# A change to a kernel

A Trainium2 kernel in raw Bass. Each change is traced through the code before it is run; then its result is given, and at the end why.

## The inputs

From the reference program:

~~~python
D_MODEL = 1024
BATCH = 1
SEQ = 512
DEPTH = 1
DEC_BATCH = 8
DEC_SEQ = 16
PAST_LEN = 256
CHUNK = 64
N_MEM = 256
N_XHEADS = 4
XHEAD_DIM = D_MODEL // N_XHEADS
D_CONV = 512
CONV_WIDTH = 31
CONV_BUF = CONV_WIDTH - 1
D_RWKV = 1024
RWKV_HEAD = 64
RWKV_HEADS = D_RWKV // RWKV_HEAD
D_DECAY_LORA = 64
D_AAA_LORA = 64
D_GATE_LORA = 128
N_BRANCH = 2
D_FF = -(-8 * D_MODEL // (3 * 256)) * 256
EPS_RMS = 1e-6
EPS_LN = 1e-5
EPS_GN = RWKV_HEAD * 1e-5
D_SHIFT = 3 * D_RWKV + D_DECAY_LORA + D_AAA_LORA + D_GATE_LORA
OFF_RWKV = 2 * D_CONV
OFF_GATE = OFF_RWKV + D_SHIFT
D_IN = OFF_GATE + N_BRANCH * D_MODEL
kernel_name = "gated_conformer_rwkv7_stream_step"
~~~

The reference program's inputs, by name, type and shape:

~~~text
x_prompt: float32 [1, 512, 1024]
x_sample: float32 [8, 16, 1024]
cache_mem_k: float32 [1, 8, 256, 4, 256]
cache_mem_v: float32 [1, 8, 256, 4, 256]
state_conv: float32 [1, 8, 30, 512]
state_shift: float32 [1, 8, 1, 3328]
state_wkv: float32 [1, 8, 16, 64, 64]
mem_prompt: float32 [1, 256, 1024]
g_norm_mix: float32 [1, 1024]
w_in: float32 [1, 1024, 6400]
mu_shift: float32 [1, 3328]
w_dw: float32 [1, 31, 512]
b_dw: float32 [1, 512]
ln_conv_g: float32 [1, 512]
ln_conv_b: float32 [1, 512]
w_o_conv: float32 [1, 512, 1024]
w0: float32 [1, 1024]
w_up: float32 [1, 64, 1024]
a0: float32 [1, 1024]
a_up: float32 [1, 64, 1024]
g_up: float32 [1, 128, 1024]
k_k: float32 [1, 1024]
k_a: float32 [1, 1024]
r_k: float32 [1, 16, 64]
ln_x_g: float32 [1, 1024]
ln_x_b: float32 [1, 1024]
w_o_rwkv: float32 [1, 1024, 1024]
w_out: float32 [1, 1024, 1024]
g_norm_x: float32 [1, 1024]
g_mem: float32 [1, 1024]
w_q_x: float32 [1, 1024, 1024]
w_k_mem: float32 [1, 1024, 1024]
w_v_mem: float32 [1, 1024, 1024]
w_o_x: float32 [1, 1024, 1024]
g_norm_ffn: float32 [1, 1024]
w_ffn_gate: float32 [1, 1024, 2816]
w_ffn_up: float32 [1, 1024, 2816]
w_ffn_down: float32 [1, 2816, 1024]
g_norm_final: float32 [1024]
~~~

## The kernel

This version passes the check below. Parts that the changes do not touch are left out, as marked.

~~~python
from contextlib import ExitStack, nullcontext
import concourse.bass as bass
import numpy as np
from concourse import mybir
F32 = mybir.dt.float32
F32R = mybir.dt.float32r
ALU = mybir.AluOpType
ACT = mybir.ActivationFunctionType
AX = mybir.AxisListType
P = 128
D = 1024
DT = D // P
SEQ = 512
NS = 8
TS = 16
NT = SEQ + NS * TS
HALF = NT // 2
DC = 512
CT = DC // P
TAPS = 31
BUF = TAPS - 1
NMEM = 256
XH = 4
HEADS = 16
# ... lines 25 to 31 left out
UW = (BUF + SEQ) + NS * (BUF + TS)
PW = (1 + SEQ) + NS * (1 + TS)
# ... lines 34 to 51 left out
SLOTS, _n = {}, 0
# ... lines 53 to 55 left out
    SLOTS[_name] = (_n, _w)
    _n += _w
NSLOT = _n
def program(nc, io):
    ctx = ExitStack()
    with ctx:
        base = -(-nc.sbuf_base // 32) * 32
        def at(name, offset, shape, dt=F32):
            return nc.alloc_sbuf_tensor_at(name, shape, dt, offset=base + offset)
        def sem(name):
            return ctx.enter_context(nc.semaphore(name))
        KB = 1024
        raw = [at(f"raw{s}", s * 4 * KB, [P, D]) for s in range(2)]
        whi = [at(f"whi{s}", (2 + s) * 4 * KB, [P, 8, P], F32R) for s in range(2)]
        wlo = [at(f"wlo{s}", (4 + s) * 4 * KB, [P, 8, P], F32R) for s in range(2)]
# ... lines 71 to 77 left out
        T20 = 4 * DT * NT
        A_O, K_O, V_O, B_O, M_O = o, o + 2 * T20, o + 3 * T20, o + 4 * T20, o + 5 * T20
        W_O = M_O + 3 * 2560 + 512
        ar = at("ar", A_O, [P, DT, 2, NT])
        kt = at("kt", K_O, [P, DT, NT])
        vt = at("vt", V_O, [P, DT, NT])
        bt = at("bt", B_O, [P, DT, NT])
        lora = at("lora", M_O, [P, NT])
# ... lines 86 to 88 left out
        xnh = at("xnh", B_O, [P, DT, NT], F32R)
        xnl = at("xnl", W_O, [P, DT, NT], F32R)
        up = at("up", W_O + T20, [P, CT, UW])
        acc = at("acc", W_O + T20 + 4 * CT * UW, [P, CT, NT])
        o = W_O + T20 + 4 * CT * UW + 4 * CT * NT
        pr = [at(f"pr{s}", o + s * 2624, [P, PW]) for s in range(2)]
        tmp = [at(f"tmp{s}", o + (2 + s) * 2624, [P, PW]) for s in range(2)]
# ... lines 96 to 98 left out
        assert o <= 212800, o
        xin = at("xin", K_O, [P, DT, NT])
        x0h = at("x0h", A_O, [P, DT, NT], F32R)
        x0l = at("x0l", A_O + T20, [P, DT, NT], F32R)
        sq = [at(f"sq{s}", V_O + s * 2560, [P, NT]) for s in range(2)]
        std = at("std", V_O + 5120, [P, NT])
# ... lines 105 to 121 stand in the diff
            n = 4 * int(np.prod(width))
            o += n
            return at(name, o - n, [P, *width])
        scb, sck, x2, bkd, vtd, sd = [None] * 6, [None] * 2, [None] * 2, [None] * 2, [None] * 2, [None] * 2
        for s in range(3):
            scb[s] = stacked(f"scb{s}", 8, 128)
# ... lines 128 to 211 left out
        ps = [ctx.enter_context(nc.psum_tensor(f"ps{i}", [P, 1024], F32)) for i in range(4)]
        CUT = 512 - HALF
        def span(t, n=NT):
            return t[:, CUT:CUT + NT] if n == NT else t[:, 0:n]
        def cut(t, h, n=NT):
            return t[:, CUT + h * HALF:CUT + (h + 1) * HALF] if n == NT else t[:, 0:n]
        def bank(g, b):
            return ps[2 * g + b // 2][:, 512 * (b % 2):512 * (b % 2) + 512]
        def const(name):
            c = CCOL[name]
            return cst[:, c:c + dict(CONSTS)[name]]
        def v1(name, k):
            if isinstance(k, int):
                return vec[:, VCOL[name] + k:VCOL[name] + k + 1]
            return vec[:, bass.ds(k + VCOL[name], 1)]
        def eps(i):
            return cst[:, CCOL["eps"] + i:CCOL["eps"] + i + 1]
        def row(a):
            return a.rearrange("p a n -> p (a n)")
        def tile_of(a, k, part=None):
            ks = slice(k, k + 1) if isinstance(k, int) else bass.ds(k, 1)
            return row(a[:, ks, :] if part is None else a[:, ks, part, :])
# ... lines 234 to 246 left out
        S = {n: sem(n) for n in names}
        raw_in = [sem(f"raw_in{s}") for s in range(2)]
        block_in = [sem(f"block_in{s}") for s in range(2)]
        mem_raw_in = [sem(f"mem_raw_in{s}") for s in range(4)]
        psum_free = [sem(f"psum_free{s}") for s in range(2)]
        g2_out = [sem(f"g2_out{s}") for s in range(2)]
        m1_out = [sem(f"m1_out{s}") for s in range(2)]
# ... lines 254 to 258 left out
        def load_memory_slots(sp):
            for m in range(MK + 2, MQ + 1):
                n = m - MK
                if n >= 4:
                    sp.wait_ge(S["w_lo"], m - 3)
                sp.dma_start(raw4[n % 4][:], io["slots"][m]).then_inc(mem_raw_in[n % 4], 16)
            sp.wait_ge(S["w_lo"], MQ - 2)
            sp.dma_start(raw[1][:], io["slots"][MQ + 1]).then_inc(raw_in[1], 16)
        def memory_hi(act, m):
            n = m - MK
            if n < 2:
                act.wait_ge(raw_in[m % 2], 16 * (m // 2) + 16)
            else:
                act.wait_ge(mem_raw_in[n % 4], 16 * ((n - 2) // 4) + 16)
            act.wait_ge(S["mm_done"], m + 1)
            nc.scalar.activation(whi[m % 2][:].rearrange("p a b -> p (a b)"), raw4[n % 4][:], ACT.Copy).then_inc(S["w_hi"], 1)
        def memory_lo(dve, m):
            dve.wait_ge(S["w_hi"], m + 1)
            dve.wait_ge(S["w_lo"], m)
            nc.vector.tensor_tensor(wlo[m % 2][:].rearrange("p a b -> p (a b)"), raw4[(m - MK) % 4][:],
                                    whi[m % 2][:].rearrange("p a b -> p (a b)").bitcast(F32), ALU.subtract).then_inc(S["w_lo"], 1)
        def load_slots(sp, lo, hi):
            with sp.Fori(0, (hi - lo) // 2) as i:
                for s in range(2):
                    if lo > 0:
# ... lines 284 to 289 stand in the diff
            act.wait_ge(raw_in[s], 16 * i + 16 * (m // 2 - elsewhere) + 16)
            if not first:
                act.wait_ge(S["mm_done"], 2 * i + (m + 1))
            nc.scalar.activation(whi[s][:].rearrange("p a b -> p (a b)"), raw[s][:], ACT.Copy).then_inc(S["w_hi"], 1)
        def await_(pool, s, value):
            pool.wait_ge(s, value)
            pool.sem_inc(S["pool_waits"], 1)
        def lo_part(eng, i, m, on=nc.gpsimd):
            s = m % 2
            eng.wait_ge(S["w_hi"], 2 * i + (m + 1))
            on.tensor_tensor(wlo[s][:].rearrange("p a b -> p (a b)"), raw[s][:],
                                    whi[s][:].rearrange("p a b -> p (a b)").bitcast(F32), ALU.subtract).then_inc(S["w_lo"], 1)
        def dense(pe, stage, hi, lo, k_tiles=DT, n=NT, part=None, split=None, inside=None):
            n0, cnt = SLOTS[stage]
            if part:
                n0, cnt = n0 + part[0], part[1]
            nh = 2 if n == NT else 1
            w = n // nh
            with pe.Fori(0, cnt // 2) as i:
                for s in range(2):
                    pe.wait_ge(S["w_lo"], 2 * i + (n0 + s + 1))
                    pe.wait_ge(psum_free[s], i + (n0 // 2 + 1))
                    for k in range(k_tiles):
                        if inside:
                            inside(s, k)
                        if split and s == 0:
                            pe.wait_ge(S[split[0]], split[1] + k + 1)
                        for q, (a, b) in enumerate(((whi[s], lo), (whi[s], hi), (wlo[s], hi))):
                            for h in range(nh):
                                last = nc.tensor.matmul(cut(ps[s], h, n), a[:, k, :], b[:, k, h * w:(h + 1) * w],
                                                        start=(k == 0 and q == 0), stop=(k == k_tiles - 1 and q == 2))
                    last.then_inc(S["mm_done"], 1)
        def stats_act(act, q, src, bufs, n=NT, loaded=None):
# ... lines 323 to 334 left out
        def norm_act(act, q, src, xh, bufs, n=NT, loaded=None):
# ... lines 336 to 364 left out
        def normed_tile(dve, q, k, s, src, gname, bufs, n=NT):
# ... lines 366 to 369 left out
        def norm_dve(dve, q, src, gname, bufs, n=NT):
# ... lines 371 to 638 left out
        def rec_act(act):
# ... lines 640 to 664 left out
            def inverse_in(c):
# ... lines 666 to 668 left out
                for q in range(4):
                    nc.scalar.activation(x2[c % 2][:, :, :, 16 * q:16 * q + 16], xd[c % 4][:].rearrange("p t n c -> p n t c"), ACT.Copy,
                                         scale=cst[:, CCOL["stream"] + q:CCOL["stream"] + q + 1]).then_inc(S["x_made"], 1)
# ... lines 672 to 703 left out
        def rec_dve(dve):
# ... lines 705 to 735 left out
            def diagonal_blocks(a, stride, off, size):
                first = a[:, 0:1, off:off + 1]
# ... lines 738 to 751 left out
            def inverse_level(m, size):
# ... lines 753 to 758 left out
                part = half_prod[:, 0:8 * size].rearrange("p (b i c) -> p b i c", b=8 // size, i=size)
# ... lines 760 to 894 left out
        def _(sp):
# ... lines 896 to 904 left out
            for j in range(CT):
                sp.dma_start(streams(up[:, j, :], BUF + SEQ, BUF + TS, 0, BUF), io["conv_in"][:, j, :, :])\
                    .then_inc(S["history_in"], 16)
            load_slots(sp, 4, SLOTS["gate"][0])
            sp.wait_ge(S["u_ready"], CT + 1)
            for s in range(2):
                sp.wait_ge(psum_free[s], CT + 1)
            sp.wait_ge(S["history_in"], 16 * CT)
# ... lines 913 to 928 stand in the diff
                sp.dma_start(smk[half, 2, :], io["consts"][half, CCOL["ident"] + 64 * h:CCOL["ident"] + 64 * h + 64])\
                    .then_inc(S["mask_in"], 16)
            rec_sp(sp)
            sp.wait_ge(S["bk_made"], 2 * NCH)
            for i in range(2):
                for h, half in enumerate((EVEN, ODD)):
                    for b in range(4):
                        sp.dma_start(ssd[i][half, :, b, :], io["ssd"][i][half, :, b, 64 * h:64 * h + 64]).then_inc(S["states_in"], 16)
            sp.wait_ge(S["s_new"], 2 * NCH)
            sp.dma_start(io["wkv_p"], sd[NCH % 2][:]).then_inc(S["stored"], 16)
# ... lines 939 to 942 left out
            for r in (0, 32):
                sp.dma_start(erows[r:r + 16, :], io["erow"]).then_inc(S["gup_in"], 16)
# ... lines 945 to 987 left out
            sp.wait_ge(S["stored"], 16 * (2 * CT + 2))
            sp.wait_ge(S["ns_out"], 32)
        @block.scalar
        def _(act):
# ... lines 992 to 995 left out
            for k in range(DT):
                act.wait_ge(S["x0_ready"], k + 1)
                nc.scalar.activation(x0h[:, k, :], xnf[k % 2][:], ACT.Copy).then_inc(S["x0h_ready"], 1)
# ... lines 999 to 1001 left out
                nc.scalar.activation(sq[k % 2][:], xin[:, k, :], ACT.Square).then_inc(S["sq_ready"], 1)
# ... lines 1003 to 1005 left out
            nc.scalar.activation(std[:], span(ps[2]), ACT.Sqrt, bias=eps(0)).then_inc(S["std_ready"], 1)
            for i in range(cnt // 2):
                if i:
                    hi_part(act, i, n0 + 1)
                hi_part(act, i, n0 + 2)
                act.wait_ge(psum_free[1], i + 2)
                nc.scalar.activation(tmp[0][:, 0:NT], tmp[1][:, 0:NT], ACT.Tanh, scale=0.5).then_inc(S["glu_gate"], 1)
                for k in (2 * i, 2 * i + 1):
                    high_tile(act, 0, k, k % 2, xnh, n_bufs)
            n0 = SLOTS["rkv"][0]
            with act.Fori(0, SHT // 2) as i:
                for s in range(2):
                    hi_part(act, i, n0 + s + 1)
                    act.wait_ge(S["mm_done"], 2 * i + (n0 + s + 3))
                    act.wait_ge(S["pr_free"], 2 * i + (s + 1))
                    nc.scalar.activation(pr[s][:, 1:1 + SEQ], ps[s][:, CUT:CUT + SEQ], ACT.Copy).then_inc(S["pr_ready"], 1)
                    nc.scalar.activation(streams(pr[s], 1 + SEQ, 1 + TS, 1, TS), by_stream(ps[s][:, CUT + SEQ:CUT + NT]),
                                         ACT.Copy).then_inc(S["pr_ready"], 1)
            act.wait_ge(S["pr_free"], 2 + SHT)
# ... lines 1025 to 1079 stand in the diff
            def by_run(a):
                return ((a[:, 0:SEQ].rearrange("p (b c) -> p b c", c=C), C), (a[:, SEQ:NT].rearrange("p (b c) -> p b c", c=TS), TS))
            def rate_factor(j):
                act.wait_ge(S["tz_ready"], 3 * j + 2)
                if j >= 2:
# ... lines 1085 to 1093 stand in the diff
                nc.scalar.activation(p_e1[s][:], p_L[s][:], ACT.Exp, scale=-DECAY / 2).then_inc(S["e_ready"], 1)
                for (dst, first), (src, _) in zip(by_run(p_m[s]), by_run(p_L[s])):
                    last = nc.scalar.activation(dst[:, :, 1:first], src[:, :, 0:first - 1], ACT.Exp, scale=-DECAY / 2)
# ... lines 1097 to 1105 stand in the diff
            act.wait_ge(S["bonus_ready"], 1)
            act.wait_ge(S["rows_zero"], 1)
            nc.scalar.activation(bon48[0:16, :], span(ps[3])[0:16, :], ACT.Copy).then_inc(S["bonus_in"], 1)
            act.wait_ge(S["prep_dve"], 9 * DT)
            rec_act(act)
            for j in range(DT):
# ... lines 1112 to 1114 left out
                if j >= 2:
                    act.wait_ge(S["square_summed"], j - 1 + 10)
                nc.scalar.activation(psq[j % 2][:], ar[:, j, 1, :], ACT.Square).then_inc(S["square_ready"], 1)
            act.wait_ge(S["var_ready"], 3)
            nc.scalar.activation(dev16[:], span(ps[3])[0:16, :], ACT.Sqrt, scale=1 / 64, bias=eps(2)[0:16, :]).then_inc(S["dev_ready"], 1)
            for j in range(DT):
                act.wait_ge(S["po_ready"], j + 1)
                nc.scalar.activation(yoh[:, j, :], po[j % 2][:], ACT.Copy).then_inc(S["yh_ready"], 1)
            act.wait_ge(S["ns_out"], 32)
            n0 = SLOTS["orwkv"][0]
            for lo, hi in ((0, 2), (2, 4)):
                with act.Fori(lo, hi) as i:
                    for s in range(2):
                        hi_part(act, i, n0 + s + 1)
                        act.wait_ge(S["mg_ready"], 2 * i + (s + 1))
                        nc.scalar.activation(tile_of(mgh, 2 * i + s), po[s][:], ACT.Copy).then_inc(S["mgh_ready"], 1)
# ... lines 1131 to 1142 left out
            for m in range(MK, MQ):
# ... lines 1144 to 1147 left out
                dst, done = ((mkt, S["mk_in"]), (mvt, S["mvt_in"]))[n // DT]
# ... lines 1149 to 1206 left out
            done = 0
# ... lines 1208 to 1225 left out
        def _(dve):
# ... lines 1227 to 1297 left out
            def late_tap(tap):
                for n, (src, dst) in enumerate(zip(windows(LATE, tap), parts(LATE))):
                    dve.wait_ge(S["late_step"], 2 * tap + (n - 1))
                    tap_of(LATE, tap, dst, src).then_inc(S["late_step"], 1)
            for t0, dest in ((0, lambda k: row(ar[:, bass.ds(k, 1), 1, :])), (8, lambda k: row(kt[:, bass.ds(k, 1), :])),
                             (16, lambda k: row(vt[:, bass.ds(k, 1), :])), (24, None)):
                with (dve.Fori(0, 4) if dest else nullcontext(0)) as i:
                    for s in range(2):
# ... lines 1306 to 1315 left out
                        nc.vector.scalar_tensor_tensor(out=by_stream(out[:, SEQ:NT]), in0=streams(tmp[s], 1 + SEQ, 1 + TS, 0, TS),
                                                       scalar=mu, in1=streams(pr[s], 1 + SEQ, 1 + TS, 1, TS),
                                                       op0=ALU.mult, op1=ALU.add).then_inc(S["pr_free"], 1)
# ... lines 1319 to 1321 left out
            n0 = SLOTS["gate"][0]
            with dve.Fori(0, 4) as i:
                for s in range(2):
                    dve.wait_ge(S["w_lo"], 2 * i + (n0 + s + 1))
                    lo_part(dve, i, n0 + s + 1, nc.vector)
# ... lines 1327 to 1330 left out
            dve.wait_ge(S["conv_step"], 6 * TAPS)
            dve.wait_ge(S["late_step"], 2 * TAPS)
            dve.sem_inc(S["conv_done"], 1)
            dve.wait_ge(S["lora_tanh"], 2)
            nc.vector.tensor_scalar(sgd[:], sgd[:], 0.5, 0.5, ALU.mult, ALU.add)
# ... lines 1336 to 1342 stand in the diff
                nc.vector.tensor_tensor(acc[:, j, :], acc[:, j, :], pr[1][:, 0:NT], ALU.mult).then_inc(S["cn_ready"], 1)
                dve.wait_ge(S["cn_ready"], 2 * j + 1)
                nc.vector.tensor_scalar(acc[:, j, :], acc[:, j, :], par[:, 32 + j:33 + j], par[:, 36 + j:37 + j], ALU.mult, ALU.add)\
                    .then_inc(S["cn_ready"], 1)
            def conv_low(j):
                dve.wait_ge(S["ch_ready"], j + 1)
                nc.vector.tensor_tensor(cl[:, j, :], acc[:, j, :], ch[:, j, :].bitcast(F32), ALU.subtract).then_inc(S["cl_ready"], 1)
            for j in range(CT):
# ... lines 1351 to 1377 stand in the diff
                    dve.wait_ge(S["prep_dve"], 9 * j + n)
                def done(ins):
                    ins.then_inc(S["prep_dve"], 1)
                dve.wait_ge(S["tz_ready"], 3 * j + 3)
                if j:
# ... lines 1383 to 1410 stand in the diff
            rec_dve(dve)
            for j in range(DT):
                dve.wait_ge(S["mb_ready"], j + 1)
                nc.vector.tensor_tensor(ar[:, j, 1, :], ar[:, j, 1, :], span(ps[j % 2]), ALU.subtract).then_inc(S["centred"], 1)
            dve.wait_ge(S["dev_ready"], 3)
            nc.vector.reciprocal(rstd16[:], dev16[:]).then_inc(S["inv_ready"], 1)
# ... lines 1417 to 1420 left out
            nc.vector.tensor_tensor(rstd48[32:48, :], rstd16[:], rstd48[0:16, :].bitcast(F32), ALU.subtract).then_inc(S["rl_ready"], 1)
            dve.wait_ge(S["centred"], DT + 4)
            for j in range(DT):
                y = ar[:, j, 1, :]
# ... lines 1425 to 1427 left out
                nc.vector.scalar_tensor_tensor(out=y, in0=y, scalar=v1("ln_x_g", j), in1=span(ps[0]), op0=ALU.mult, op1=ALU.mult)\
# ... lines 1429 to 1432 left out
                nc.vector.tensor_tensor(bv[:], vt[:, j, :], span(ps[1]), ALU.mult).then_inc(S["post_dve"], 1)
# ... lines 1434 to 1440 left out
                nc.vector.tensor_tensor(po[j % 2][:], y, span(ps[2 + j % 2]), ALU.mult).then_inc(S["po_ready"], 1)
# ... lines 1442 to 1463 left out
            def add_residual(stage, bufs=None):
                n0 = SLOTS[stage][0]
                part = (2 * DT + 1) * squared[0] + 1
# ... lines 1467 to 1552 left out
            done = 0
# ... lines 1554 to 1576 left out
        def _(pool):
            for s in range(2):
                nc.gpsimd.memset(pr[s][:, 0:1], 0.0).then_inc(S["pr_zero"], 1)
            nc.gpsimd.memset(lora[0:48, :], 0.0).then_inc(S["pr_zero"], 1)
            await_(pool, S["pr_zero"], 3)
            nc.gpsimd.tensor_copy(bon48[:], lora[0:48, :]).then_inc(S["rows_zero"], 1)
            for i in range(4):
                if i == 2:
                    await_(pool, S["w_lo"], 1)
# ... lines 1586 to 1590 left out
                nc.gpsimd.tensor_tensor(sqp[i % 2][:], sq[0][:], sq[1][:], ALU.add).then_inc(S["sqp_ready"], 1)
# ... lines 1592 to 1597 left out
            with pool.Fori(0, SHT // 2) as i:
                for s in range(2):
                    await_(pool, S["pr_free"], 2 * i + (s + 1))
                    nc.gpsimd.tensor_copy(streams(pr[s], 1 + SEQ, 1 + TS, 0, 1),
                                          shin[:, bass.ds(2 * i + s, 1), :].rearrange("p a (b c) -> p (a b) c", c=1))\
                        .then_inc(S["pad_ready"], 1)
                    lo_part(pool, i, n0 + s + 1)
                    await_(pool, S["pr_ready"], 4 * i + (2 * s + 2))
                    nc.gpsimd.tensor_copy(row(shout[:, bass.ds(2 * i + s, 1), 0:1]), pr[s][:, SEQ:SEQ + 1])
                    nc.gpsimd.tensor_copy(shout[:, bass.ds(2 * i + s, 1), 1:1 + NS].rearrange("p a (b c) -> p (a b) c", c=1),
                                          streams(pr[s], 1 + SEQ, 1 + TS, TS, 1)).then_inc(psum_free[s], 1)
            n0 = SLOTS["gate"][0]
            pool.wait_ge(S["w_lo"], n0 + 9)
            with pool.Fori(0, 4) as i:
                for s in range(2):
                    lo_part(pool, i, n0 + 8 + s + 1)
                    await_(pool, psum_free[s], i + (n0 // 2 + 4 + 2))
                    pool.dma_start(io["g2"][bass.ds(2 * i + s, 1), :, :].rearrange("a p n -> (a p) n"), tmp[s][:, 0:NT])\
                        .then_inc(g2_out[s], 16)
# ... lines 1617 to 1626 stand in the diff
            nc.gpsimd.tensor_copy(rstd48[:], erows[:, 0:NT]).then_inc(S["rows_zero"], 1)
            await_(pool, S["gup_in"], 64)
            nc.gpsimd.tensor_copy(erow48[:], erows[:]).then_inc(S["erow_ready"], 1)
            for j in range(DT):
                await_(pool, S["yh_ready"], j + 1)
                nc.gpsimd.tensor_tensor(yol[:, j, :], po[j % 2][:], yoh[:, j, :].bitcast(F32), ALU.subtract).then_inc(S["yl_ready"], 1)
            n0 = SLOTS["orwkv"][0]
            with pool.Fori(0, 4) as i:
                for s in range(2):
                    lo_part(pool, i, n0 + s + 1)
                    await_(pool, S["mgh_ready"], 2 * i + (s + 1))
                    nc.gpsimd.tensor_tensor(tile_of(mgl, 2 * i + s), po[s][:], tile_of(mgh, 2 * i + s).bitcast(F32), ALU.subtract)\
                        .then_inc(S["mgl_ready"], 1)
            for stage in ("out", "q"):
                n0 = SLOTS[stage][0]
                if stage == "q":
                    pool.wait_ge(S["w_lo"], n0 + 1)
                with pool.Fori(0, 4) as i:
# ... lines 1645 to 1655 left out
            done = 0
            for c, n in enumerate(THIRDS):
                n0 = SLOTS[f"f{c}"][0]
                with pool.Fori(0, n) as i:
                    lo_part(pool, i, n0 + 2)
                    lo_part(pool, i, n0 + 3)
                    await_(pool, S["fhh_ready"], i + (done + 1))
                    nc.gpsimd.tensor_tensor(tile_of(hdl, i), fhd[:], tile_of(hdh, i).bitcast(F32), ALU.subtract).then_inc(S["fhl_ready"], 1)
# ... lines 1664 to 1670 left out
        def _(pe):
            pe.sem_inc(psum_free[0], 1)
            pe.sem_inc(psum_free[1], 1)
            pe.sem_inc(S["mm_done"], 2)
            pe.wait_ge(S["consts_in"], 32)
            def square_sum(s, k):
# ... lines 1677 to 1680 left out
                for h in range(2):
                    last = nc.tensor.matmul(cut(ps[2], h), const("mean_d"), sqp[i % 2][:, h * HALF:(h + 1) * HALF],
                                            start=(i == 0), stop=(i == 3))
                if i < 3:
                    last.then_inc(S["sq_summed"], 2)
                else:
                    last.then_inc(S["ms_ready"], 1)
            dense(pe, "glu", x0h, x0l, part=(0, 2), split=("x0l_ready", 0), inside=square_sum)
            pe.wait_ge(S["ms_ready"], 1)
            pe.sem_inc(S["sq_summed"], 2)
# ... lines 1691 to 1700 stand in the diff
                                                start=(j == 0), stop=(j == CT - 1))
# ... lines 1702 to 1750 stand in the diff
            pe.wait_ge(S["gup_in"], 64)
            pe.wait_ge(S["y_in"], 2 * NCH + 4)
            for j in range(DT):
                if j >= 2:
                    pe.wait_ge(S["centred"], j - 1 + 4)
                for h in range(2):
                    last = nc.tensor.matmul(cut(ps[j % 2], h), hmean[:], ar[:, j, 1, h * HALF:(h + 1) * HALF], start=True, stop=True)
                last.then_inc(S["mb_ready"], 1)
            for j in range(DT):
                pe.wait_ge(S["square_ready"], j + 13)
                head_sum(j, psq[j % 2], S["square_summed"] if j < DT - 1 else S["var_ready"])
            pe.wait_ge(S["rl_ready"], 1)
            pe.wait_ge(S["erow_ready"], 1)
            for j in range(DT):
                cols = slice(P * j, P * j + P)
# ... lines 1766 to 1775 left out
                if j == 1:
                    pe.wait_ge(S["dev_ready"], 3)
# ... lines 1778 to 1786 left out
            nc.tensor.matmul(ps[2][:, 0:NMEM], const("mean_d"), memsum[:], start=True, stop=True).then_inc(S["ms_ready"], 1)
# ... lines 1788 to 1867 left out
            done = 0
            for c, n in enumerate(THIRDS):
                if c == 0:
                    dense(pe, "f0", fnh, fnl, part=(0, 2), split=("xl_ready", 3 * DT),
                          inside=lambda s, k: norm_pe(pe, 3, n3_bufs) if (s, k) == (0, 4) else None)
# ... lines 1873 to 1876 left out
def kernel(**inputs):
# ... lines 1878 to 1904 left out
    consts, wmask, smask, erow, xmask = tables(_np)
# ... lines 1906 to 1923 left out
    io = {k: nc.dram_tensor("in_" + k, v.shape, f32, kind="ExternalInput").ap() for k, v in arrays.items()}
# ... lines 1925 to 1938 left out
def tables(np_):
# ... lines 1940 to 1954 left out
    cols = [(i < j), (i <= j), (i < j) & same, (i <= j) & same]
    cols += [((i // 2 ** L) % 2 == 1) & (j // 2 ** L == i // 2 ** L - 1) for L in range(LEVELS)]
    cols.append(cols[4].T)
    cols = [np_.tile(c, (2, 1)) for c in cols[:4]] + [np_.kron(np_.eye(2), c) for c in cols[4:]]
# ... lines 1959 to 1961 left out
    smask = np_.tile((~start).astype(f)[None], (P, 1))
    erow = head.transpose(2, 1, 0).reshape(HEADS, D)
# ... lines 1964 to 1966 left out
~~~

## The check

Each version is built for the chip and then run in the instruction-level simulator with its race detector on. The run must end, and the outputs must be finite and agree with the reference within bounds. A version can fail by a data race, a semaphore race, a deadlock, NaN or inf, wrong values, a read of memory that it has not written, or a refusal by the build. The simulator fills memory that was never written with NaN and refuses most reads of bytes that still belong to an earlier tile.

## Change 1, to the kernel above

~~~diff
--- before.py
+++ after.py
@@ -105,17 +105,23 @@
         rstd = at("rstd", V_O + 7680, [P, NT])
         sqp = [at(f"sqp{s}", V_O + 15360 + s * 2560, [P, NT]) for s in range(2)]
         xnf = [at(f"xnf{s}", V_O + 10240 + s * 2560, [P, NT]) for s in range(2)]
-        ch = at("ch", W_O, [P, CT, NT], F32R)
-        cl = at("cl", W_O + T20 // 2, [P, CT, NT], F32R)
-        lw = at("lw", W_O + T20, [P, D])
-        erow = at("erow", W_O + T20 + 4096, [16, D])
-        smask = at("smask", W_O + T20 + 8192, [P, NT])
-        slot_o = [W_O + q * 2560 for q in range(8)] + [W_O + T20 + 4 * CT * UW + q * 2560 for q in range(13)]
-        def pair(name):
-            return [at(f"{name}{s}", slot_o.pop(0), [P, NT]) for s in range(2)]
-        p_l, p_L, p_m, p_e1, p_ta, p_kf, p_kk, p_b2, p_rk = [
-            pair(n) for n in ("p_l", "p_L", "p_m", "p_e1", "p_ta", "p_kf", "p_kk", "p_b2", "p_rk")]
-        rn = at("rn", slot_o.pop(0), [16, NT])
+        ch = at("ch", W_O + T20, [P, CT, NT], F32R)
+        cl = at("cl", B_O + T20 // 2, [P, CT, NT], F32R)
+        erow = at("erow", W_O + T20 + 4 * CT * NT, [16, D])
+        acc_o = W_O + T20 + 4 * CT * UW
+        tmp_o = acc_o + 4 * CT * NT + 2 * 2624
+        def slots_at(offset, *names):
+            return [at(n, offset + q * 2560, [P, NT]) for q, n in enumerate(names)]
+        p_kf, p_m = slots_at(W_O, "p_kf0", "p_kf1"), slots_at(W_O + 5120, "p_m0", "p_m1")
+        p_l, p_ta = slots_at(W_O + 10240, "p_l0", "p_l1"), slots_at(W_O + 15360, "p_ta0", "p_ta1")
+        p_L = slots_at(acc_o, "p_L0", "p_L1")
+        p_kk, p_b2 = slots_at(acc_o + 5120, "p_kk", "p_b2")
+        p_e1 = slots_at(tmp_o, "p_e0", "p_e1")
+        p_rk = at("p_rk", tmp_o + 5120, [P, NT])
+        lw = at("lw", tmp_o + 7680, [P, D])
+        smask = at("smask", W_O + 64000, [P, NT])
+        rn = at("rn", W_O + 64000 + 2560, [16, NT])
+        assert tmp_o + 7680 + 4096 <= W_O + 63232
         o = W_O
         def stacked(name, *width):
             nonlocal o
@@ -284,6 +290,17 @@
                         sp.wait_ge(S["w_lo"], 2 * i + (lo + s - 1))
                     sp.dma_start(raw[s][:], io["slots"][bass.ds(2 * i + (lo + s), 1), :, :].rearrange("a p n -> (a p) n"))\
                         .then_inc(raw_in[s], 16)
+        def conv_high(act, m):
+            s = m % 2
+            act.wait_ge(raw_in[s], 16 * (m // 2) + 16)
+            act.wait_ge(S["mm_done"], m + 1)
+            nc.scalar.activation(whi[s][:, 0:CT, :].rearrange("p a b -> p (a b)"), raw[s][:, 0:DC], ACT.Copy).then_inc(S["w_hi"], 1)
+        def conv_low_weight(dve, m):
+            s = m % 2
+            dve.wait_ge(S["w_hi"], m + 1)
+            dve.wait_ge(S["w_lo"], m)
+            nc.vector.tensor_tensor(wlo[s][:, 0:CT, :].rearrange("p a b -> p (a b)"), raw[s][:, 0:DC],
+                                    whi[s][:, 0:CT, :].rearrange("p a b -> p (a b)").bitcast(F32), ALU.subtract).then_inc(S["w_lo"], 1)
         def hi_part(act, i, m, first=False):
             s = m % 2
             elsewhere = len(range(MK + 2 + s, MQ + 1, 2)) if m > MQ else 0
@@ -913,16 +930,15 @@
             for j in range(CT):
                 sp.dma_start(io["conv_p"][:, j, :], up[:, j, SEQ:SEQ + BUF]).then_inc(S["stored"], 16)
                 sp.dma_start(io["conv_s"][:, j, :, :], streams(up[:, j, :], BUF + SEQ, BUF + TS, TS, BUF)).then_inc(S["stored"], 16)
+            sp.dma_start(lw[:], io["lw"]).then_inc(S["lw_in"], 16)
+            sp.dma_start(smask[:], io["smask"]).then_inc(S["lw_in"], 16)
             load_slots(sp, SLOTS["gate"][0], SLOTS["conv"][0])
             for s in range(2):
                 sp.wait_ge(psum_free[s], SLOTS["gate"][0] // 2 + 1)
             sp.dma_start(io["shift_out"], shout[:]).then_inc(S["stored"], 16)
+            sp.wait_ge(S["cs_ready"], CT)
+            sp.dma_start(erow[:], io["erow"]).then_inc(S["lw_in"], 16)
             load_slots(sp, SLOTS["conv"][0], SLOTS["orwkv"][0] + 2)
-            sp.wait_ge(S["cs_ready"], CT)
-            sp.wait_ge(S["stored"], 16 * (2 * CT + 1))
-            sp.dma_start(lw[:], io["lw"]).then_inc(S["lw_in"], 16)
-            sp.dma_start(erow[:], io["erow"]).then_inc(S["lw_in"], 16)
-            sp.dma_start(smask[:], io["smask"]).then_inc(S["lw_in"], 16)
             for h, half in enumerate((EVEN, ODD)):
                 levels = io["wmask"][half, 256:256 + 128 * (LEVELS + 1)].rearrange("p (l c) -> p l c", c=128)
                 sp.dma_start(smk[half, 0:2, :], levels[:, 4:6, 64 * h:64 * h + 64]).then_inc(S["mask_in"], 16)
@@ -1025,55 +1041,59 @@
             nc.scalar.activation(lora[0:64, :], lora[0:64, :], ACT.Tanh).then_inc(S["lora_tanh"], 1)
             nc.scalar.activation(sgd[:], sgd[:], ACT.Tanh, scale=0.5).then_inc(S["lora_tanh"], 1)
             n0 = SLOTS["gate"][0]
-            with act.Fori(0, 4) as i:
-                for s in range(2):
-                    hi_part(act, i, n0 + s + 1)
-                    act.wait_ge(S["mm_done"], 2 * i + (n0 + s + 3))
-                    nc.scalar.activation(row(ar[:, bass.ds(2 * i + s, 1), 0, :]), span(ps[s]),
-                                         ACT.Tanh, scale=0.5).then_inc(psum_free[s], 1)
-            def rwkv_gate(i, first):
-                for s in range(2):
-                    hi_part(act, i, n0 + 8 + s + 1)
-                    act.wait_ge(S["mm_done"], 2 * i + (n0 + 8 + s + 3))
-                    if not first:
-                        act.wait_ge(g2_out[s], 16 * i)
-                    nc.scalar.activation(tmp[s][:, 0:NT], span(ps[s]), ACT.Tanh, scale=0.5).then_inc(psum_free[s], 1)
-            rwkv_gate(0, True)
-            rwkv_gate(1, False)
+            for j in range(DT):
+                hi_part(act, 0, n0 + j + 1)
+                if j >= 2:
+                    act.wait_ge(S["square_summed"], j - 1)
+                nc.scalar.activation(tmp[j % 2][:, 0:NT], kt[:, j, :], ACT.Square, scale=v1("k_k", j)).then_inc(S["square_ready"], 1)
+                act.wait_ge(S["mm_done"], n0 + j + 3)
+                nc.scalar.activation(ar[:, j, 0, :], span(ps[j % 2]), ACT.Tanh, scale=0.5).then_inc(psum_free[j % 2], 1)
+            def rwkv_gate(j):
+                s = j % 2
+                act.wait_ge(S["mm_done"], n0 + 8 + j + 3)
+                if j >= 2:
+                    act.wait_ge(g2_out[s], 16 * (j // 2))
+                nc.scalar.activation(tmp[s][:, 0:NT], span(ps[s]), ACT.Tanh, scale=0.5).then_inc(psum_free[s], 1)
+            def gate_high(j):
+                hi_part(act, 0, n0 + 8 + j)
+            gate_high(1)
+            act.wait_ge(S["var_ready"], 1)
+            nc.scalar.activation(rn[:], span(ps[3])[0:16, :], ACT.Sqrt).then_inc(S["dev_ready"], 1)
             act.wait_ge(S["stored"], 16 * 2 * CT)
             for j in range(CT):
                 act.wait_ge(S["centred"], j + 1)
                 nc.scalar.activation(up[:, j, 0:NT], acc[:, j, :], ACT.Square).then_inc(S["square_ready"], 1)
-            rwkv_gate(2, False)
-            act.wait_ge(S["var_ready"], 1)
+            rwkv_gate(0)
+            gate_high(2)
+            rwkv_gate(1)
+            gate_high(3)
+            act.wait_ge(S["var_ready"], 2)
             nc.scalar.activation(pr[0][:, 0:NT], span(ps[2]), ACT.Sqrt, bias=eps(1)).then_inc(S["dev_ready"], 1)
-            rwkv_gate(3, False)
+            rwkv_gate(2)
+            gate_high(4)
+            rwkv_gate(3)
+            gate_high(5)
             for j in range(CT):
                 act.wait_ge(S["cn_ready"], 2 * j + 2)
                 nc.scalar.activation(up[:, j, 0:NT], acc[:, j, :], ACT.Tanh).then_inc(S["ct_ready"], 1)
+            rwkv_gate(4)
+            gate_high(6)
             for j in range(CT):
                 act.wait_ge(S["cs_ready"], j + 1)
                 nc.scalar.activation(ch[:, j, :], acc[:, j, :], ACT.Copy).then_inc(S["ch_ready"], 1)
-            for s in range(2):
-                act.wait_ge(g2_out[s], 64)
-            n0 = SLOTS["conv"][0]
-            with act.Fori(0, 4) as i:
-                for s in range(2):
-                    hi_part(act, i, n0 + s + 1)
-                    act.wait_ge(S["square_summed"], 2 * i + (s + 2))
-                    nc.scalar.activation(tmp[s][:, 0:NT], tile_of(kt, 2 * i + s), ACT.Square, scale=v1("k_k", 2 * i + s))\
-                        .then_inc(S["square_ready"], 1)
-            act.wait_ge(S["var_ready"], 2)
-            nc.scalar.activation(rn[:], span(ps[3])[0:16, :], ACT.Sqrt).then_inc(S["dev_ready"], 1)
-            act.wait_ge(m1_out[0], 64)
-            act.wait_ge(m1_out[1], 64)
-            act.wait_ge(S["lw_in"], 48)
+            rwkv_gate(5)
+            gate_high(7)
+            rwkv_gate(6)
+            conv_high(act, SLOTS["conv"][0])
+            rwkv_gate(7)
+            conv_high(act, SLOTS["conv"][0] + 1)
             def low_rank(j):
                 s = j % 2
-                act.wait_ge(S["z_ready"], j + 1)
+                act.wait_ge(S["z_ready"], 2 * j + 1)
                 if j >= 2:
                     act.wait_ge(S["prep_dve"], 9 * (j - 2) + 4)
                 nc.scalar.activation(p_l[s][:], span(ps[0]), ACT.Tanh, scale=0.5, bias=par[:, j:j + 1]).then_inc(S["tz_ready"], 1)
+                act.wait_ge(S["z_ready"], 2 * j + 2)
                 nc.scalar.activation(p_ta[s][:], span(ps[1]), ACT.Tanh, scale=0.5, bias=par[:, 8 + j:9 + j]).then_inc(S["tz_ready"], 1)
                 act.wait_ge(S["tz_ready"], 3 * j + 1)
                 nc.scalar.activation(p_l[s][:], p_l[s][:], ACT.Identity, bias=eps(3)).then_inc(S["tz_ready"], 1)
@@ -1085,9 +1105,12 @@
                     act.wait_ge(S["prep_dve"], 9 * (j - 2) + 8)
                 nc.scalar.activation(p_kf[j % 2][:], p_ta[j % 2][:], ACT.Identity, scale=par[:, 16 + j:17 + j], bias=par[:, 24 + j:25 + j])\
                     .then_inc(S["kf_ready"], 1)
+            c0 = SLOTS["conv"][0]
             act.wait_ge(S["params"], 4)
             low_rank(0)
             rate_factor(0)
+            for s in range(2):
+                act.wait_ge(g2_out[s], 64)
             for j in range(DT):
                 s = j % 2
                 act.wait_ge(S["prep_dve"], 9 * j + 1)
@@ -1097,9 +1120,15 @@
                 last.then_inc(S["e_ready"], 1)
                 act.wait_ge(S["e_ready"], 4 * j + 2)
                 nc.scalar.activation(p_L[s][:], p_L[s][:], ACT.Exp, scale=DECAY / 2).then_inc(S["e_ready"], 1)
+                if j < 3:
+                    conv_high(act, c0 + 2 * j + 2)
+                elif j == 3:
+                    hi_part(act, 0, c0 + DT)
                 if j + 1 < DT:
                     low_rank(j + 1)
                     rate_factor(j + 1)
+                if j < 3:
+                    conv_high(act, c0 + 2 * j + 3)
                 act.wait_ge(S["e_ready"], 4 * j + 3)
                 nc.scalar.activation(wcum[:, j, 0:NCH], p_e1[s][:, C - 1:SEQ:C], ACT.Copy)
                 nc.scalar.activation(wcum[:, j, NCH:NCH + NS], p_e1[s][:, SEQ + TS - 1:NT:TS], ACT.Copy).then_inc(S["e_ready"], 1)
@@ -1336,7 +1365,10 @@
             dve.wait_ge(S["cmean_ready"], 1)
             for j in range(CT):
                 nc.vector.tensor_tensor(acc[:, j, :], acc[:, j, :], span(ps[3]), ALU.subtract).then_inc(S["centred"], 1)
-            dve.wait_ge(S["dev_ready"], 1)
+            nc.vector.tensor_scalar(rn[:], rn[:], 1e-12, None, ALU.max).then_inc(S["rn_ready"], 1)
+            dve.wait_ge(S["rn_ready"], 1)
+            nc.vector.reciprocal(rn[:], rn[:]).then_inc(S["rn_ready"], 1)
+            dve.wait_ge(S["dev_ready"], 2)
             nc.vector.reciprocal(pr[1][:, 0:NT], pr[0][:, 0:NT]).then_inc(S["inv_ready"], 1)
             dve.wait_ge(S["inv_ready"], 1)
             for j in range(CT):
@@ -1351,27 +1383,24 @@
                 dve.wait_ge(S["ct_ready"], j + 1)
                 nc.vector.scalar_tensor_tensor(out=acc[:, j, :], in0=up[:, j, 0:NT], scalar=1.0, in1=acc[:, j, :],
                                                op0=ALU.add, op1=ALU.mult).then_inc(S["cs_ready"], 1)
-                if j:
-                    conv_low(j - 1)
-            conv_low(CT - 1)
             n0 = SLOTS["conv"][0]
-            def gated_conv(i, first):
-                for s in range(2):
-                    dve.wait_ge(S["mm_done"], 2 * i + (n0 + s + 3))
-                    if not first:
-                        dve.wait_ge(m1_out[s], 16 * i)
-                    nc.vector.scalar_tensor_tensor(out=pr[s][:, 0:NT], in0=tile_of(ar, 2 * i + s, 0), scalar=1.0,
-                                                   in1=span(ps[s]), op0=ALU.add, op1=ALU.mult).then_inc(psum_free[s], 1)
-            gated_conv(0, True)
-            with dve.Fori(1, 4) as i:
-                gated_conv(i, False)
-            dve.wait_ge(S["dev_ready"], 2)
-            nc.vector.tensor_scalar(rn[:], rn[:], 1e-12, None, ALU.max).then_inc(S["rn_ready"], 1)
-            dve.wait_ge(S["rn_ready"], 1)
-            nc.vector.reciprocal(rn[:], rn[:]).then_inc(S["rn_ready"], 1)
+            dve.wait_ge(psum_free[1], n0 // 2 + 1)
             for s in range(2):
                 nc.vector.memset(p_m[s][:, 0:SEQ:C], 1.0)
                 nc.vector.memset(p_m[s][:, SEQ:NT:TS], 1.0).then_inc(S["rn_ready"], 1)
+            for j in range(CT):
+                conv_low(j)
+            conv_low_weight(dve, n0 + 1)
+            def gated_conv(c):
+                s = c % 2
+                dve.wait_ge(S["mm_done"], n0 + c + 3)
+                if c >= 2:
+                    dve.wait_ge(m1_out[s], 16 * (c // 2))
+                nc.vector.scalar_tensor_tensor(out=pr[s][:, 0:NT], in0=ar[:, c, 0, :], scalar=1.0, in1=span(ps[2]),
+                                               op0=ALU.add, op1=ALU.mult).then_inc(psum_free[s], 1)
+            dve.wait_ge(S["stored"], 16 * (2 * CT + 1))
+            dve.wait_ge(S["lw_in"], 48)
+            dve.wait_ge(S["cl_ready"], CT)
             for j in range(DT):
                 s = j % 2
                 def made(n):
@@ -1383,28 +1412,38 @@
                     made(0)
                 done(nc.vector.tensor_tensor_scan(p_L[s][:], smask[:], p_l[s][:], 0.0, ALU.mult, ALU.add))
                 dve.wait_ge(S["rnb_ready"], j + 1)
-                done(nc.vector.scalar_tensor_tensor(out=p_kk[s][:], in0=kt[:, j, :], scalar=v1("k_k", j), in1=span(ps[2]),
+                done(nc.vector.scalar_tensor_tensor(out=p_kk[:], in0=kt[:, j, :], scalar=v1("k_k", j), in1=span(ps[0]),
                                                     op0=ALU.mult, op1=ALU.mult))
+                if 1 <= j <= 4:
+                    gated_conv(2 * j - 1)
+                    if j < 4:
+                        conv_low_weight(dve, n0 + 2 * j + 1)
                 dve.wait_ge(S["kf_ready"], j + 1)
                 done(nc.vector.tensor_tensor(p_kf[s][:], p_kf[s][:], kt[:, j, :], ALU.mult))
                 made(2)
-                done(nc.vector.scalar_tensor_tensor(out=p_b2[s][:], in0=p_ta[s][:], scalar=1.0, in1=p_kk[s][:],
+                done(nc.vector.scalar_tensor_tensor(out=p_b2[:], in0=p_ta[s][:], scalar=1.0, in1=p_kk[:],
                                                     op0=ALU.add, op1=ALU.mult))
                 made(3)
-                if j >= 2:
-                    dve.wait_ge(S["bonus_used"], j - 1)
-                done(nc.vector.scalar_tensor_tensor(out=p_rk[s][:], in0=ar[:, j, 1, :], scalar=v1("r_k", j), in1=p_kf[s][:],
+                if j:
+                    dve.wait_ge(S["bonus_used"], j)
+                done(nc.vector.scalar_tensor_tensor(out=p_rk[:], in0=ar[:, j, 1, :], scalar=v1("r_k", j), in1=p_kf[s][:],
                                                     op0=ALU.mult, op1=ALU.mult))
                 dve.wait_ge(S["e_ready"], 4 * j + 3)
                 made(4)
-                done(nc.vector.scalar_tensor_tensor(out=bt[:, j, :], in0=p_b2[s][:], scalar=0.5, in1=p_L[s][:],
+                done(nc.vector.scalar_tensor_tensor(out=bt[:, j, :], in0=p_b2[:], scalar=0.5, in1=p_L[s][:],
                                                     op0=ALU.mult, op1=ALU.mult))
+                if j < 4:
+                    gated_conv(2 * j)
                 dve.wait_ge(S["rn_ready"], 4)
-                done(nc.vector.scalar_tensor_tensor(out=ar[:, j, 0, :], in0=p_kk[s][:], scalar=-1.0, in1=p_m[s][:],
+                done(nc.vector.scalar_tensor_tensor(out=ar[:, j, 0, :], in0=p_kk[:], scalar=-1.0, in1=p_m[s][:],
                                                     op0=ALU.mult, op1=ALU.mult))
                 made(5)
                 done(nc.vector.tensor_tensor(kt[:, j, :], p_kf[s][:], p_L[s][:], ALU.mult))
                 done(nc.vector.tensor_tensor(ar[:, j, 1, :], ar[:, j, 1, :], p_e1[s][:], ALU.mult))
+                if j < 3:
+                    conv_low_weight(dve, n0 + 2 * j + 2)
+            for s in range(2):
+                dve.wait_ge(m1_out[s], 64)
             dve.wait_ge(S["prep_dve"], 9 * DT)
             dve.wait_ge(S["e_ready"], 4 * DT)
             dve.wait_ge(S["mask_in"], 64)
@@ -1617,10 +1656,11 @@
             n0 = SLOTS["conv"][0]
             with pool.Fori(0, 4) as i:
                 for s in range(2):
-                    lo_part(pool, i, n0 + s + 1)
                     await_(pool, psum_free[s], i + (n0 // 2 + 2))
                     pool.dma_start(io["m1"][bass.ds(2 * i + s, 1), :, :].rearrange("a p n -> (a p) n"), pr[s][:, 0:NT])\
                         .then_inc(m1_out[s], 16)
+            pool.wait_ge(S["w_lo"], n0 + DT)
+            lo_part(pool, 0, n0 + DT)
             await_(pool, S["y_ready"], 2 * NCH + 2)
             nc.gpsimd.memset(erows[:], 0.0).then_inc(S["rows_zero"], 1)
             await_(pool, S["rows_zero"], 2)
@@ -1691,10 +1731,19 @@
             dense(pe, "glu", x0h, x0l, part=(2, 6))
             dense(pe, "rkv", xnh, xnl, split=("xl_ready", 0))
             dense(pe, "lora", xnh, xnl)
-            dense(pe, "gate", xnh, xnl, part=(0, 8))
-            dense(pe, "gate", xnh, xnl, part=(8, 4))
+            def head_sum(j, src, done):
+                for h in range(2):
+                    last = nc.tensor.matmul(cut(ps[3], h)[0:16, :], const("head_sum")[:, 16 * j:16 * j + 16],
+                                            src[:, h * HALF:(h + 1) * HALF], start=(j == 0), stop=(j == DT - 1))
+                last.then_inc(done, 1)
+            for i in range(4):
+                dense(pe, "gate", xnh, xnl, part=(2 * i, 2))
+                for j in (2 * i, 2 * i + 1):
+                    pe.wait_ge(S["square_ready"], j + 1)
+                    head_sum(j, tmp[j % 2], S["square_summed"] if j < DT - 1 else S["var_ready"])
             def conv_mean():
                 pe.wait_ge(S["conv_done"], 1)
+                pe.wait_ge(S["dev_ready"], 1)
                 for j in range(CT):
                     for h in range(2):
                         last = nc.tensor.matmul(cut(ps[3], h), const("mean_c"), acc[:, j, h * HALF:(h + 1) * HALF],
@@ -1702,49 +1751,65 @@
                 last.then_inc(S["cmean_ready"], 1)
             def conv_variance():
                 for j in range(CT):
-                    pe.wait_ge(S["square_ready"], j + 1)
+                    pe.wait_ge(S["square_ready"], DT + j + 1)
                     for h in range(2):
                         last = nc.tensor.matmul(cut(ps[2], h), const("mean_c"), up[:, j, h * HALF:(h + 1) * HALF],
                                                 start=(j == 0), stop=(j == CT - 1))
                     last.then_inc(S["square_summed"] if j < CT - 1 else S["var_ready"], 1)
-            conv_mean()
-            dense(pe, "gate", xnh, xnl, part=(12, 2), inside=lambda s, k: conv_variance() if (s, k) == (1, 0) else None)
-            dense(pe, "gate", xnh, xnl, part=(14, 2))
-            def head_sum(j, src, done):
-                for h in range(2):
-                    last = nc.tensor.matmul(cut(ps[3], h)[0:16, :], const("head_sum")[:, 16 * j:16 * j + 16],
-                                            src[:, h * HALF:(h + 1) * HALF], start=(j == 0), stop=(j == DT - 1))
-                last.then_inc(done, 1)
-            for i in range(4):
-                dense(pe, "conv", ch, cl, k_tiles=CT, part=(2 * i, 2), split=("cl_ready", 0) if i == 0 else None)
-                for j in (2 * i, 2 * i + 1):
-                    pe.wait_ge(S["square_ready"], j + 5)
-                    head_sum(j, tmp[j % 2], S["square_summed"] if j < DT - 1 else S["var_ready"])
+            dense(pe, "gate", xnh, xnl, part=(8, 2), inside=lambda s, k: conv_mean() if (s, k) == (0, 1) else None)
+            dense(pe, "gate", xnh, xnl, part=(10, 2), inside=lambda s, k: conv_variance() if (s, k) == (0, 4) else None)
+            dense(pe, "gate", xnh, xnl, part=(12, 4))
+            n0 = SLOTS["conv"][0]
+            def conv_slot(c):
+                s, m = c % 2, n0 + c
+                pe.wait_ge(S["w_lo"], m + 1)
+                if c:
+                    pe.wait_ge(psum_free[1 - s], (m - 1) // 2 + 2)
+                else:
+                    pe.wait_ge(S["dev_ready"], 2)
+                for k in range(CT):
+                    if c == 0:
+                        pe.wait_ge(S["cl_ready"], k + 1)
+                    for q, (a, b) in enumerate(((whi[s], cl), (whi[s], ch), (wlo[s], ch))):
+                        for h in range(2):
+                            last = nc.tensor.matmul(cut(ps[2], h), a[:, k, :], b[:, k, h * HALF:(h + 1) * HALF],
+                                                    start=(k == 0 and q == 0), stop=(k == CT - 1 and q == 2))
+                last.then_inc(S["mm_done"], 1)
+            def low_rank(j):
+                cols = slice(P * j, P * j + P)
+                for s in range(2):
+                    half = slice(64 * s, 64 * s + 64)
+                    if j == 0:
+                        pe.wait_ge(psum_free[s], n0 // 2 + 1)
+                    elif s == 0:
+                        pe.wait_ge(S["prep_dve"], 9 * (j - 1) + 2)
+                    else:
+                        pe.wait_ge(S["tz_ready"], 3 * j - 1)
+                    for h in range(2):
+                        last = nc.tensor.matmul(cut(ps[s], h), lw[half, cols], lora[half, h * HALF:(h + 1) * HALF], start=True, stop=True)
+                    last.then_inc(S["z_ready"], 1)
             pe.wait_ge(S["lora_tanh"], 2)
-            pe.wait_ge(psum_free[0], SLOTS["orwkv"][0] // 2 + 1)
-            pe.wait_ge(psum_free[1], SLOTS["orwkv"][0] // 2 + 1)
             pe.wait_ge(S["lw_in"], 48)
+            low_rank(0)
             for j in range(DT):
-                if j:
-                    pe.wait_ge(S["tz_ready"], 3 * j - 1)
                 cols = slice(P * j, P * j + P)
-                for h in range(2):
-                    nc.tensor.matmul(cut(ps[0], h), lw[0:64, cols], lora[0:64, h * HALF:(h + 1) * HALF], start=True, stop=True)
-                for h in range(2):
-                    last = nc.tensor.matmul(cut(ps[1], h), lw[64:128, cols], lora[64:128, h * HALF:(h + 1) * HALF], start=True, stop=True)
-                last.then_inc(S["z_ready"], 1)
-                if j:
-                    pe.wait_ge(S["prep_dve"], 9 * (j - 1) + 2)
-                else:
+                pe.wait_ge(S["tz_ready"], 3 * j + 1)
+                if j == 0:
                     pe.wait_ge(S["rn_ready"], 2)
                 for h in range(2):
-                    last = nc.tensor.matmul(cut(ps[2], h), erow[:, cols], rn[:, h * HALF:(h + 1) * HALF], start=True, stop=True)
+                    last = nc.tensor.matmul(cut(ps[0], h), erow[:, cols], rn[:, h * HALF:(h + 1) * HALF], start=True, stop=True)
                 last.then_inc(S["rnb_ready"], 1)
+                if j < 4:
+                    conv_slot(2 * j)
+                if j + 1 < DT:
+                    low_rank(j + 1)
+                if j < 4:
+                    conv_slot(2 * j + 1)
                 if j:
                     pe.wait_ge(S["prep_dve"], 9 * (j - 1) + 5)
-                    head_sum(j - 1, p_rk[(j - 1) % 2], S["bonus_used"])
+                    head_sum(j - 1, p_rk, S["bonus_used"])
             pe.wait_ge(S["prep_dve"], 9 * (DT - 1) + 5)
-            head_sum(DT - 1, p_rk[(DT - 1) % 2], S["bonus_ready"])
+            head_sum(DT - 1, p_rk, S["bonus_ready"])
             pe.wait_ge(S["prep_dve"], 9 * DT)
             pe.wait_ge(S["mask_in"], 64)
             rec_pe(pe)
~~~

### Trace

1. Hunks in order.
- Layout: ch moves to W_O+T20, cl to B_O+T20/2; erow, lw, smask, rn and the p_* buffers are re-placed; p_kk, p_b2, p_rk become single.
- conv_high and conv_low_weight are new and touch raw, whi, wlo, w_hi, w_lo.
- SP: the lw and smask loads move before the gate loads; erow waits on cs_ready.
- ACT: gate loops are unrolled, k_k squares move into the gate phase, and conv weights interleave with preparation.
- DVE: rn is computed earlier; gated_conv (now reading ps[2]) and conv_low_weight interleave with preparation.
- Pool: the conv lo_part is dropped except slot n0+8.
- PE: head_sum moves into the gate phase; conv_slot writes ps[2]; low_rank and rnb share ps[0] and ps[1].

2. Sizes. NT=640, T20=4·8·640=20480, UW=542+8·46=910, so up is 14560 B and acc is 10240 B. acc_o=W_O+35040; pr starts at W_O+45280, 2·2624=5248; tmp_o=W_O+50528. tmp0 spans to 53152 and tmp1 to 55776. p_e0 is 50528–53088, p_e1 53088–55648, p_rk 55648–58208, lw 58208–62304. The assert needs 62304 ≤ 63232, which holds. smask is W_O+64000–66560 and rn ends at 69120. What lies at 55776–69120 is declared in lines left out.

3. ch at W_O+20480–30720 lies over up (20480–35040). erow takes W_O+30720–34816, also in up. p_kf, p_m, p_l and p_ta fill W_O–20480, exactly xnl. cl takes B_O+10240–20480, the upper half of xnh and of bt (tiles 4–7). p_L0, p_L1, p_kk and p_b2 fill acc_o–acc_o+10240, exactly acc.

4. Does ch overwrite live up? ACT writes ch[j] at up bytes 2560j–2560j+2560; up row j begins at 3640j and is read through NT (2560 B). The DVE reads `up[:, j, 0:NT]` in cs. ch[0] covers 0–2560, which is up row 0, released by cs_ready 1. ch[1] is 2560–5120, touching row 1 (3640–6200), released by cs_ready 2. ch[2] is 5120–7680: rows 1 and 2 (7280–9840), released by cs_ready 3. ch[3] is 7680–10240: row 2 only (row 3 starts 10920). ACT's own Tanh writes precede, and cs_ready orders them through ct_ready. The conv_p/conv_s stores were awaited at `stored` 16·2·CT. erow at 10240–14336 touches row 3 and waits for cs_ready CT. Closed.

5. cl over xnh: conv_low(j) runs after `dve.wait_ge(psum_free[1], n0 // 2 + 1)`. The old rule for psum_free in dense: slot m waits m//2+1 before use, so value n0//2+1 means the last gate slot (odd) has been evacuated by ACT, after mm_done of every gate slot. xnh and xnl are then dead. The p_m memset (W_O+5120, in xnl) also sits after this wait. ACT's p_l write follows z_ready, itself after PE's psum_free waits. Closed.

6. cl over bt: bt[:, j] for j≥4 is written by DVE in preparation while conv_slot reads cl. conv_slot(7) is issued by PE in j=3. DVE at j=4 runs gated_conv(7), waiting `mm_done` n0+7+3, before the bt write of j=4. Closed. bt[:, 0..3] covers the lower xnh, dead.

7. p_L and p_kk over acc: does ch (ACT) or conv_low (DVE) still read acc? DVE runs conv_low before, then waits `cl_ready` CT; ch preceded cl by ch_ready. ACT touches p_L only after prep_dve. Closed.

8. p_e1 over tmp: p_e0/p_e1 are written by ACT after `g2_out[s]` 64 for both. p_e1 begins inside tmp0; both are covered. p_rk starts at 55648, in tmp1's tail, whose NT columns end at 53152+2560=55712. DVE writes p_rk after made(3), and kf_ready j+1; kf comes from ACT's rate_factor(0), issued before the g2_out wait. So does p_rk at j=0 precede the g2 store of tmp1? The j=0 p_rk write follows `gated_conv(1)`? That call needs 1≤j, so not at j=0. PE's conv_slot(0) is not waited on at j=0 before p_rk.

9. What holds p_rk[0] then? Its bytes 55648–55712 overlap tmp1 columns 624–639. The g2 DMA on tmp1 for gate 7 is issued by Pool after psum_free[1] reaches the last value. DVE's waits before p_rk at j=0: psum_free[1] n0//2+1 (the store's source is written, not read), ch_ready, w_hi, w_lo, stored, lw_in 48, cl_ready, tz_ready 3, rnb_ready 1, kf_ready 1, made(2), made(3), bonus none. None includes g2_out at 64: ACT waits for that count after rate_factor(0), and its e_ready increments follow that. The e_ready wait `4 * j + 3` stands after the p_rk write. The tz_ready, rnb_ready and kf_ready chains all start from ACT instructions ahead of the g2_out wait. So the last Pool read of tmp1 and the j=0 p_rk write share 64 B with no printed ordering wait between them. It needs the store to be slow to do harm, yet the accesses are unordered.

10. PE gate phase. head_sum(j) waits square_ready j+1; ACT issues each square before that slot's Tanh. conv_mean in slot 8 at k=1 waits conv_done and dev_ready 1; ACT's rn Sqrt reads ps[3] after var_ready 1. conv_variance in slot 10 needs squares 9–12, issued before rwkv_gate(0). It writes ps[2] beside a live group in ps[0], different banks. This phase moves.

11. Weight chain at conv. mm_done starts at 2, so conv_high(m) at m+1 waits for slot m-2. conv_low_weight waits w_lo m, in order. Pool's last gate trip makes w_lo for conv slot 0, since it passes n0+8+8. Pool handles n0+DT last, after w_lo n0+DT. Nothing circular here.

12. PSUM turn for conv slots. All use ps[2], so conv_slot(c) waits for gated_conv(c-1): `pe.wait_ge(psum_free[1 - s], (m - 1) // 2 + 2)`. After the gates both psum_free values are n0/2+1. c=1 needs psum_free[0] ≥ n0/2+2, given by gated_conv(0). c=2 needs psum_free[1] ≥ n0/2+2, given by gated_conv(1). c=3 needs psum_free[0] ≥ (n0+2)/2+2 = n0/2+3, given only by gated_conv(2).

13. First trip, j=0. PE: low_rank(0), rnb, conv_slot(0), low_rank(1) after prep_dve 2, then conv_slot(1) waiting for gated_conv(0). DVE j=0: scan, kk, kf, b2, p_rk with no bonus wait, e_ready 3, bt, gated_conv(0), rest, conv_low_weight(n0+2). ACT gives e_ready 3 before conv_high(c0+2), whose mm_done needs only slot 0. PE then finishes conv_slot(1). With `if j:` false, no head_sum is issued in j=0.

14. Second trip, j=1. PE order: rnb, conv_slot(2), low_rank(2), conv_slot(3), then `head_sum(j - 1, p_rk, S["bonus_used"])`. DVE order: scan, kk, gated_conv(1), conv_low_weight(n0+3), kf, b2, `dve.wait_ge(S["bonus_used"], j)` with j=1, p_rk, bt, and only then gated_conv(2). conv_slot(2) proceeds after gated_conv(1). conv_slot(3) waits for psum_free[0] = n0/2+3.

15. Can anything else break this? bonus_used 1 comes from head_sum(0), behind conv_slot(3) on PE. psum_free[0] n0/2+3 comes from gated_conv(2), behind the bonus_used wait on DVE. PE's queue cannot run the later matmuls ahead of its waiting one: the Trainium skill's PSUM page says matmuls start and complete in program order. DVE is strict FIFO. The earlier double-buffered p_rk waited only from j=2 for j-1, so trip 1 had no such wait; the single p_rk introduces it. No printed line adds another bonus_used increment.

16. Weighing. The PE–DVE cycle at j=1 is closed on every schedule: conv_slot(3) → gated_conv(2) → p_rk(1) → head_sum(0) → conv_slot(3). The unordered p_rk write against the g2 store of tmp1 is a second fault, earlier in program order but dependent on timing and detection. Forecast: the run stops with PE and DVE waiting on each other.

Verdict before the run: it deadlocks (chance of passing: 3 in 100).

### Result

The version failed with a data race.

~~~text
RaceCondition: Single-core race (core 0)
WRITE(p_rk_105) without proper synchronization with prior op READ(tmp1_74) that updates g2_out1 to 64, but this WRITE only waited on g2_out1 >= 48. The prior op is SDMA packets on SWDGE queue 0 (qPoolDynamic) engines 0,1,2,3,4,5,6,7,8,9,10,11,12,13,14,15 (#7 on engine 0).
Prior Instruction I-5255 :  PL DMACopy out=[dt.float32@tmp_g2_set:R[Pool_tmp_5253][[640, 128], [1, 640]], R64[Pool_bcreg1_lo:Pool_bcreg1_hi]] in=[dt.float32@tmp1_74_set:[[649, 128], [1, 640]], R64[Pool_bcreg1_lo:Pool_bcreg1_hi]] queue=qPoolDynamic mode=Copy oob_is_err=True cce_op=AluOpType.bypass single_packet=False ant_dge_precooked=False  update:S[g2_out1]+=16
Current Instruction I-3433 : DVE TensorScalarPtr wait:S[prep_dve]>=3 out=[dt.float32@p_rk_105_set:[[640, 128], [1, 640]]] in=[dt.float32@ar_59_set+640:[[10240, 128], [1, 640]], dt.float32@vec_57_set+78:[[258, 128], [1, 1]], dt.float32@p_kf0_91_set:[[640, 128], [1, 640]]] op0=AluOpType.mult reverse0=False op1=AluOpType.mult reverse1=False apply_transpose=False is_tensor_scalar_addr=False is_scalar_tensor_tensor=True is_tensor_tensor_scan=False negate_second_output=False  update:S[prep_dve]++1
  F
~~~

## Trying a fix

Step 9 found this: the WRITE of p_rk_105, I-3433, has waited g2_out1 only to 48, while I-5255's READ of tmp1_74 raises it to 64. The repair supplies that count on the DVE before `p_rk` at j=0, and also breaks step 16's cycle by reordering PE.

~~~diff
--- before.py
+++ after.py
@@ -1427,4 +1427,6 @@
                 if j:
                     dve.wait_ge(S["bonus_used"], j)
+                else:
+                    dve.wait_ge(g2_out[1], 64)
                 done(nc.vector.scalar_tensor_tensor(out=p_rk[:], in0=ar[:, j, 1, :], scalar=v1("r_k", j), in1=p_kf[s][:],
                                                     op0=ALU.mult, op1=ALU.mult))
@@ -1804,9 +1806,9 @@
                 if j + 1 < DT:
                     low_rank(j + 1)
-                if j < 4:
-                    conv_slot(2 * j + 1)
                 if j:
                     pe.wait_ge(S["prep_dve"], 9 * (j - 1) + 5)
                     head_sum(j - 1, p_rk, S["bonus_used"])
+                if j < 4:
+                    conv_slot(2 * j + 1)
             pe.wait_ge(S["prep_dve"], 9 * (DT - 1) + 5)
             head_sum(DT - 1, p_rk, S["bonus_ready"])
~~~

The DVE now sees g2_out1 at 64 before its first p_rk write; Pool reaches that store without later DVE work. head_sum(j-1) needs only the previous trip's p_rk, so bonus_used arrives before conv_slot(2j+1) waits for gated_conv(2j). Counts and addresses stay. The remaining risk is an overlap with a buffer declared in left-out lines, or a race that the first one hid; a pass is more likely than not. Chance of passing: 72 in 100.

The patched version failed with a data race.

~~~text
RaceCondition: Single-core race (core 0)
WRITE(ar_59) without proper synchronization with prior op READ(ar_59) which is DVE instruction #429, but this WRITE is only synchronized with DVE instructions through #426.
Prior Instruction I-3439 : DVE TensorScalarPtr wait:S[mm_done]>=53 out=[dt.float32@pr0_71_set:[[649, 128], [1, 640]]] in=[dt.float32@ar_59_set:[[10240, 128], [1, 640]], 1, dt.float32@ps2_set+192:[[1024, 128], [1, 640]]] op0=AluOpType.add reverse0=False op1=AluOpType.mult reverse1=False apply_transpose=False is_tensor_scalar_addr=False is_scalar_tensor_tensor=True is_tensor_tensor_scan=False negate_second_output=False  update:S[psum_free0]++1
[cut]
~~~

### A second try, on top of the first

The p_rk race is gone and the run has passed that write; a fault that it hid now shows. I-3439 waits for mm_done 53, which is n0+3, so it is `gated_conv(0)` at j=0: it reads `ar[:, 0, 0, :]`. The next DVE compute instruction writes `-p_kk * p_m` into the same tile. Its waits cover only DVE work through #426, while the read is #429; the rest of the message is cut. The change put `gated_conv(2 * j)` directly ahead of the ar write, and only at j=0 are the two tiles the same. gated_conv(1) has later prep_dve counts waited before its write, and tiles 2 to 7 are read in earlier trips, behind made(0), or in trip 3 likewise. A repair must wait for the read's own increment, psum_free[0] at n0//2+2.

~~~diff
--- before.py
+++ after.py
@@ -1437,4 +1437,5 @@
                 if j < 4:
                     gated_conv(2 * j)
+                    dve.wait_ge(psum_free[0], n0 // 2 + j + 2)
                 dve.wait_ge(S["rn_ready"], 4)
                 done(nc.vector.scalar_tensor_tensor(out=ar[:, j, 0, :], in0=p_kk[:], scalar=-1.0, in1=p_m[s][:],
~~~

psum_free[0] stands at n0//2+1 after the gates and gains one per even gated_conv, so n0//2+j+2 is the count that the instruction just issued supplies. The wait needs nothing from another engine beyond what that instruction needs, and so adds no cycle. What remains is a further fault behind this one, likely in overlaps that rest on left-out lines or in the recurrence that follows. Chance of passing: 72 in 100.

The patched version passed the check.

The pass confirms that both races are gone and that the reordered PE program ends; the patched version was not run on a chip. No run tested the `head_sum` move alone. The last patch cures its race but adds unneeded order: for j=1 to 3 the tile written was not read just before. "A repair must wait for the read's own increment" is too strong: a later DVE increment also serves, as for tile 1.

## Why change 1 failed

The rule for the first fault follows from the message: an engine's write must be ordered after a DMA's earlier read of the same bytes, for instance by its own engine's wait for the read's full increment or through another engine that has waited for it. Before the change p_rk0, at acc_o+20480, already overlapped tmp1, whose data ended at acc_o+20672. What protected it was ACT's wait for `g2_out[s]` 64 ahead of the conv phase and so of everything that led to p_rk.

A chip can be harmed there: the Trainium skill's overview calls unsynchronised access to the same memory a real hazard, and a late store would carry p_rk values into g2. That harm was not run.

The second fault has the same rule within one engine: program order alone did not satisfy the check for a DVE write after a DVE read. Before the change every `gated_conv` preceded the rn instructions and memsets, whose increments DVE awaited through `rn_ready` 4 before the first ar write. No run shows that a chip is harmed by this one.

The trace in hindsight. Step 16 went wrong, not the search for the first race. It called that fault "earlier in program order but dependent on timing and detection". The checker needs no slow store: it asks which semaphore value the write waited on, so it reports the pair in trip 0, before trip 1 can block.

The cycle of steps 14 and 15 recounts correctly, but no run showed it: the first two runs stopped at a race, and the patched version has `head_sum(j - 1, ...)` ahead of `conv_slot(2 * j + 1)`.

Step 9 missed that p_rk0 overlapped tmp1 before the change. Step 13 passed over the second race: it lists "gated_conv(0), rest" without asking what separates that read of `ar[:, 0, 0, :]` from the write of the same tile.

To carry over. When buffers are re-placed and waits move later, compare each new byte range with the old buffer's real extent and its last reads and writes, by DMA or by any engine. If no wait orders an overlap, rank it by where its second access stands in the program, even when a certain deadlock follows. When loops are interleaved, ask the same of reads and writes on one engine.
